# A change to a kernel

A Trainium2 kernel in Tile. Each change is traced through the code before it is run; then its result is given, and at the end why.

## The inputs

From the reference program:

~~~python
D_MODEL = 1024
BATCH = 1
SEQ = 1024
DEPTH = 1
DEC_BATCH = 8
DEC_SEQ = 1
PAST_LEN = 8192
PAGE_SIZE = 128
MIX_W = D_MODEL
POOL_W = MIX_W // 2
RWKV_W = MIX_W - POOL_W
POOL_WINDOWS = (2, 4, 8, 16)
N_POOL_GROUPS = len(POOL_WINDOWS)
POOL_GC = POOL_W // N_POOL_GROUPS
POOL_BUF = max(POOL_WINDOWS) - 1
HEAD_DIM = 64
N_HEADS = RWKV_W // HEAD_DIM
W_LORA = 64
A_LORA = 64
G_LORA = 128
SHIFT_W = 3 * RWKV_W + W_LORA + A_LORA + G_LORA
IN_W = POOL_W + SHIFT_W
D_FF = 4 * D_MODEL
RMS_EPS = 1e-6
GN_EPS = 64e-5
NORM_EPS = 1e-12
kernel_name = 'hymba_pool_rwkv7_decode_step'
_first_inputs = setup_inputs
_narrow_inputs = setup_inputs
~~~

The reference program's inputs, by name, type and shape:

~~~text
x_prompt: float32 [1, 1024, 1024]
x_sample: float32 [8, 1, 1024]
state_wkv: float32 [1, 8, 8, 64, 64]
state_shift: float32 [1, 8, 1, 1792]
state_pool: float32 [1, 8, 15, 512]
norm1_g: float32 [1, 1024]
w_in: float32 [1, 1024, 2304]
shift_mu: float32 [1, 1792]
pool_w: float32 [1, 4, 128, 128]
pool_scale: float32 [1, 512]
w0: float32 [1, 512]
w_lora_up: float32 [1, 64, 512]
a0: float32 [1, 512]
a_lora_up: float32 [1, 64, 512]
g_lora_up: float32 [1, 128, 512]
k_k: float32 [1, 512]
k_a: float32 [1, 512]
r_k: float32 [1, 8, 64]
ln_x_g: float32 [1, 512]
ln_x_b: float32 [1, 512]
w_out: float32 [1, 1024, 1024]
norm2_g: float32 [1, 1024]
w_up: float32 [1, 1024, 4096]
w_down: float32 [1, 4096, 1024]
norm_f_g: float32 [1024]
~~~

## The kernel

This version passes the check below.

~~~python
from contextlib import ExitStack
import numpy as np
import concourse.bass as bass
from concourse import mybir
F32 = mybir.dt.float32
F32R = mybir.dt.float32r
AF = mybir.ActivationFunctionType
ALU = mybir.AluOpType
AX = mybir.AxisListType
PSUM = bass.MemoryType.PSUM
DRAM = bass.MemoryType.DRAM
P = 128
D = 1024
NP = 1024
NDEC = 8
T = NP + NDEC
BLK = [(0, 512), (512, 260), (772, 260)]
SEG = [(0, 256), (256, 256), (512, 256), (768, 264)]
HALF = [(0, 512), (512, 520)]
KT = D // P
NJ = 14
BIG = 1.0e38
LEAD = 600
LEADX = 300
LEADS = 1000
LEADW = 0
LEADE = 200
LEADI = 500
LEADJ = 500
NMA = 4
NRKV = 2
NWR = 4
NWH = 6
NX = 2
QUEUE = 1
ORDER = """R0 S0 R1 S1 P00 I0 Q P01 C0 I1 P02 C1 R2 S2 R3 T S3 L I2 R4 C2 I3 R5 C3 S4 S5 I4 R6 C4 I5 R7 C5 S6 S7 I6 P10 C6 I7 P11 P12 D"""
NBV = 4
NSEG = 4
V_G1, V_MU, V_PS, V_A0, V_KK, V_KA, V_RK, V_LG, V_LB, V_G2, V_GF, V_W0 = 0, 8, 22, 26, 30, 34, 38, 42, 46, 50, 58, 66
NVEC = 70
C_ID, C_MS, C_BO, C_CJ, C_ON, C_D = 0, 128, 256, 384, 512, 640
C_RC = C_D + 520
NCONST = C_RC + 64
def shape_constants():
    c = np.zeros((P, NCONST), np.float32)
    p = np.arange(P)
    s = p % 64
    c[:, C_ID:C_ID + 128] = np.eye(P)
    t = np.arange(64)
    c[:, C_MS:C_MS + 64] = s[:, None] < t[None, :]
    c[:, C_MS + 64:C_MS + 128] = s[:, None] <= t[None, :]
    same = (p[:, None] // 64) == (p[None, :] // 64)
    c[:, C_BO:C_BO + 128] = same
    c[:, C_CJ:C_CJ + 128] = np.eye(P) - same / 64.0
    c[:, C_ON:C_ON + 128] = 1.0
    c[:, C_D:C_D + 520] = np.arange(520) % 65 > 0
    for g, w in enumerate((2, 4, 8, 16)):
        c[:, C_RC + 16 * g:C_RC + 16 * g + 16] = 1.0 / np.minimum(w, np.arange(16) + 1)
    return c
class Unit:
    def __init__(self, hp, half):
        self.hp, self.half = hp, half
        self.nm = f"{hp}_{half}"
class Block:
    def __init__(self, n):
        self.q, self.b = n // 2 % 2, n % 2 + 2 * (n // 4)
        self.nm = f"{self.q}_{self.b}"
        self.U, self.AR, self.RB, self.BKT = {}, {}, {}, {}
def build(nc, tc, I, O, dbg=None):
    with ExitStack() as ctx:
        _build(ctx, nc, tc, I, O, dbg or {})
def _build(ctx, nc, tc, I, O, dbg):
    V, A, PE, SY, GP = nc.vector, nc.scalar, nc.tensor, nc.sync, nc.gpsimd
    def f32(ap):
        return ap.bitcast(F32)
    def act(out, in_, func=AF.Copy, bias=0.0, scale=1.0, **k):
        A.activation(out, in_, func, bias=bias, scale=scale, **k)
    def open_pool(stack, name, bufs=1, **k):
        return stack.enter_context(tc.tile_pool(name=name, bufs=bufs, **k))
    R = (slice(0, 64), slice(64, 128))
    QM = (A, GP, SY)[QUEUE]
    A.preload_act_table_set("natural_log_exp_and_others")
    cp = open_pool(ctx, "const")
    wp = open_pool(ctx, "weights")
    ps_d = open_pool(ctx, "psd", 2, space=PSUM)
    ps_m = open_pool(ctx, "psm", 2, space=PSUM)
    dr = open_pool(ctx, "scratch", space=DRAM)
    mix_d = [[dr.tile([P, HALF[i][1]], F32, name=f"mix{k}_{i}") for i in range(2)] for k in range(KT)]
    cst = cp.tile([P, NCONST], F32, name="cst")
    vec = cp.tile([P, NVEC], F32, name="vec")
    SY.dma_start(vec, I["vecs"])
    ident = cst[:, C_ID:C_ID + 128]
    MS = cst[:, C_MS:C_MS + 128]
    BO = cst[:, C_BO:C_BO + 128]
    CJ = cst[:, C_CJ:C_CJ + 128]
    ON = cst[:, C_ON:C_ON + 128]
    DM = cst[:, C_D:C_D + 520]
    col = lambda base, i: vec[:, base + i:base + i + 1]
    sm = cp.tile([P, 4], F32, name="sm")
    for i, v in enumerate((1e-6, 1e-12, 64e-5, -0.5)):
        V.memset(sm[:, i:i + 1], v)
    EPS6, EPS12, EPSG, MHALF = (sm[:, i:i + 1] for i in range(4))
    ona = cp.tile([P, 26], F32, name="ona")
    omu, oka, na0, nw0 = ona[:, 0:14], ona[:, 14:18], ona[:, 18:22], ona[:, 22:26]
    V.tensor_scalar(omu, vec[:, V_MU:V_MU + 14], -1.0, 1.0, ALU.mult, ALU.add)
    V.tensor_scalar(oka, vec[:, V_KA:V_KA + 4], -1.0, 1.0, ALU.mult, ALU.add)
    V.tensor_scalar(nw0, vec[:, V_W0:V_W0 + 4], -1.0, None, ALU.mult)
    V.tensor_scalar(na0, vec[:, V_A0:V_A0 + 4], -1.0, None, ALU.mult)
    def rstd(out, ps, ms, tmp):
        act(ms, ps, AF.Identity, bias=EPS6, scale=1.0 / D)
        act(tmp, ms, AF.Ln)
        act(out, tmp, AF.Exp, scale=-0.5)
        V.tensor_tensor(tmp, out, out, op=ALU.mult)
        V.scalar_tensor_tensor(tmp, tmp, -0.5, ms, ALU.mult, ALU.mult)
        V.scalar_tensor_tensor(out, tmp, 1.5, out, ALU.add, ALU.mult)
    def sigm(out, in_, bias, scale, last_bias=0.0):
        act(out, in_, AF.Exp, bias=bias, scale=scale)
        V.tensor_scalar(out, out, BIG, None, ALU.min)
        act(out, out, AF.Ln, bias=1.0)
        act(out, out, AF.Exp, scale=-1.0, bias=last_bias)
    def weights(src, into=None):
        out = []
        n = int(np.prod(src.shape[1:]))
        for o in range(0, n, 512):
            w = min(512, n - o)
            raw = wp.tile([P, 512], F32, tag="wr", name="wr", bufs=NWR)
            if len(src.shape) > 2:
                GP.dma_start(raw.rearrange("p (m c) -> p m c", c=P), src)
            else:
                GP.dma_start(raw[:, :w], src[:, o:o + w])
            if into:
                h, l = into
            else:
                h = wp.tile([P, 512], F32R, tag="wh", name="wh", bufs=NWH)
                l = wp.tile([P, 512], F32R, tag="wl", name="wl", bufs=NWH)
            with tc.high_priority(offset=LEADW):
                act(h[:, :w], raw[:, :w])
                V.tensor_tensor(l[:, :w], raw[:, :w], f32(h[:, :w]), op=ALU.subtract)
            out += [(h[:, c:c + P], l[:, c:c + P]) for c in range(0, w, P)]
        return out
    def gemm(ps, w, ops):
        n = 3 * len(ops)
        i = 0
        for (h, l), (mh, ml) in zip(w, ops):
            for lhs, rhs in ((h, mh), (h, ml), (l, mh)):
                PE.matmul(ps, lhs, rhs, start=i == 0, stop=i == n - 1)
                i += 1
    st_left, st_x, st_s = ExitStack(), ExitStack(), ExitStack()
    zp = open_pool(st_left, "zp", reuse_waits="tile")
    rcp = open_pool(st_left, "rcp", reuse_waits="tile")
    ps_c = open_pool(st_left, "psc", 1, space=PSUM)
    pcs = ps_c.tile([P, 512], F32, name="pcs")
    ps_i = open_pool(st_left, "psi", 1, space=PSUM)
    ps_y = open_pool(st_left, "psy", 2, space=PSUM)
    s1 = open_pool(st_s, "s1", reuse_waits="tile")
    pp = open_pool(st_x, "pp", side="right", reuse_waits="tile")
    xp = open_pool(st_x, "xp", side="right", reuse_waits="tile")
    big = lambda nm, t="u0": pp.tile([P, 536], F32, tag="p" + t, name=nm)
    X = {}
    def token_block(b):
        c0, n = SEG[b]
        xh = xp.tile([P, KT, 264], F32R, tag="xh", name=f"xh{b}", bufs=NX)
        xl = xp.tile([P, KT, 264], F32R, tag="xl", name=f"xl{b}", bufs=NX)
        rs = xp.tile([P, 264], F32, tag="rs", name=f"rs{b}", bufs=NX)
        X[b] = (xh, xl, rs)
        acc = big(f"acc{b}", "f" if b % 2 else "e")[:, :512].rearrange("p (k t) -> p k t", k=2)
        raw = []
        def parts(k):
            if b == 0:
                xr = big(f"xr{b}_{k}", ("u0", "u1", "d0", "d1")[k // 2])
            elif b == 1:
                xr = s1.tile([P, 512 if k > 2 else 520], F32, tag=("w", "a", "t", "kk")[k // 2], name=f"xr{b}_{k}")
            else:
                xr = wp.tile([P, 512], F32, tag="wr", name=f"xr{b}_{k}", bufs=NWR)
            xr = xr[:, :512].rearrange("p (k t) -> p k t", k=2)
            raw.append(xr)
            SY.dma_start(xr, I["xT"][:, k:k + 2, c0:c0 + 256])
            for i in range(2):
                x, g, h = xr[:, i, :], col(V_G1, k + i), xh[:, k + i, :256]
                act(h, x, scale=g)
                V.scalar_tensor_tensor(xl[:, k + i, :256], x, g, f32(h), ALU.mult, ALU.subtract)
        def square(k):
            xr = raw[k // 2]
            if k:
                act(xr, xr, AF.Square)
                V.tensor_tensor(acc, acc, xr, op=ALU.add)
            else:
                act(acc, xr, AF.Square)
        for k in range(0, KT, 2):
            parts(k)
            if b > 1:
                square(k)
            if b == 0 and k == 2:
                yield
        yield
        if b < 2:
            for k in range(0, KT, 2):
                square(k)
        ss = (ps_i if b < 2 else ps_d).tile([P, 512], F32, tag="i" if b < 2 else "d", name=f"ss{b}")
        for i in range(2):
            PE.matmul(ss[:, :256], ON, acc[:, i, :], start=i == 0, stop=i == 1)
        if b == 3:
            xd, xg = (s1.tile([P, KT, NDEC], F32, tag=x, name=f"xd{x}") for x in ("t", "kk"))
            SY.dma_start(xd, I["xT"][:, :, NP:])
            V.tensor_tensor(xg, xd, vec[:, V_G1:V_G1 + 8].unsqueeze(2).to_broadcast([P, KT, NDEC]), op=ALU.mult)
            act(xh[:, :, 256:264], xg)
            V.tensor_tensor(xl[:, :, 256:264], xg, f32(xh[:, :, 256:264]), op=ALU.subtract)
            V.tensor_tensor(xg, xd, xd, op=ALU.mult)
            V.tensor_reduce(xd[:, 0, :], xg.rearrange("p k b -> p b k"), axis=AX.X, op=ALU.add)
            PE.matmul(ss[:, 256:264], ON, xd[:, 0, :], start=True, stop=True)
        ms, t = (s1.tile([P, 264], F32, tag="pr", name=f"{x}{b}", bufs=3) for x in ("ms", "tt"))
        with tc.high_priority(offset=LEADX if b > 1 else 0):
            rstd(rs[:, :n], ss[:, :n], ms[:, :n], t[:, :n])
        yield
    def project_block(m, w, b, use):
        n = SEG[b][1]
        first = m == 17 and b < 2
        ps = (ps_y if first else ps_d).tile([P, 512], F32, tag="y" if first else "d", name=f"pj{m}_{b}")
        gemm(ps[:, :n], w, [(X[b][0][:, k, :n], X[b][1][:, k, :n]) for k in range(KT)])
        with tc.high_priority(offset=LEADE):
            use(b, n, ps, X[b][2])
    ahead, late = {}, {}
    def project(m, half, use):
        w = ahead.pop(m, None) or weights(I["w_in"][m])
        for b in (2 * half, 2 * half + 1):
            if b in late:
                with tc.high_priority(offset=LEADX):
                    next(late.pop(b))
            project_block(m, w, b, use)
    tailU = zp.tile([P, 4, 23], F32, name="tailU")
    tailS = zp.tile([P, NJ, 9], F32, name="tailS")
    prevT = zp.tile([P, NJ, NDEC], F32, name="prevT")
    carry = zp.tile([P, NJ], F32, name="carry")
    def shifted(j, half, out):
        mu = col(V_MU, j)
        def use(b, n, ps, rs):
            l0 = 256 * (b % 2)
            pr = s1.tile([P, 264], F32, tag="pr", name=f"pr{j}_{b}", bufs=3)
            V.tensor_tensor(pr[:, :n], ps[:, :n], rs[:, :n], op=ALU.mult)
            act(out[:, l0:l0 + n], pr[:, :n], scale=omu[:, j:j + 1])
            d = out[:, l0 + 1:l0 + 256]
            V.scalar_tensor_tensor(d, pr[:, 0:255], mu, d, ALU.mult, ALU.add)
            if b:
                d = out[:, l0:l0 + 1]
                V.scalar_tensor_tensor(d, carry[:, j:j + 1], mu, d, ALU.mult, ALU.add)
            if b < 3:
                act(carry[:, j:j + 1], pr[:, 255:256])
            else:
                d = out[:, l0 + 256:l0 + 264]
                V.scalar_tensor_tensor(d, prevT[:, j, :], mu, d, ALU.mult, ALU.add)
                act(tailS[:, j, :], pr[:, 255:264])
        project(4 + j, half, use)
    wup, aup, lol = (zp.tile([P, 512], F32R, name=x) for x in ("wup", "aup", "lol"))
    glu = zp.tile([P, 512], F32, name="glu")
    Zt = {}
    def low_rank(half):
        n = HALF[half][1]
        z0 = big(f"z0{half}", "f")
        zw, za = (zp.tile([P, 520], F32R, tag=x, name=f"{x}{half}") for x in ("zw", "za"))
        z1 = zp.tile([P, 520], F32, tag="z1", name=f"z1{half}", bufs=2)
        shifted(12, half, z0)
        shifted(13, half, z1)
        sigm(z0[0:64, :n], z0[0:64, :n], 0.0, 2.0)
        V.tensor_scalar(z0[0:64, :n], z0[0:64, :n], -2.0, 1.0, ALU.mult, ALU.add)
        for z, r, q in ((zw, R[0], R[1]), (za, R[1], R[0])):
            act(z[r, :n], z0[r, :n])
            V.tensor_tensor(z[q, :n], z0[r, :n], f32(z[r, :n]), op=ALU.subtract)
        sigm(z1[:, :n], z1[:, :n], 0.0, -1.0)
        Zt[half] = (zw, za, z1)
    def lora_up(ps, w, hp, z, r, cs):
        hcol = slice(hp * P, (hp + 1) * P)
        PE.matmul(ps, w[:, hcol], z[:, cs], start=True, stop=False)
        PE.matmul(ps, lol[r, hcol], z[r, cs], start=False, stop=True)
    dvec = zp.tile([P, 4, 5, NDEC], F32, name="dvec")
    rocol = zp.tile([P, 4, NDEC], F32, name="rocol")
    def rkv(U):
        U.k, U.r, U.v = (s1.tile([P, 520], F32, tag=x, name=f"{x}{U.nm}", bufs=NRKV) for x in "krv")
        for t, base in ((U.k, 4), (U.r, 0), (U.v, 8)):
            shifted(base + U.hp, U.half, t)
    Sf = [zp.tile([P, 2, 64], F32, name=f"Sf{q}") for q in range(2)]
    blocks = [Block(n) for n in range(8)]
    def stage1(U):
        hp, nm = U.hp, U.nm
        zw, za, _ = Zt[U.half]
        r3 = lambda x: x.rearrange("p (c t) -> p c t", t=64)
        tmp = lambda x, w=512: s1.tile([P, w], F32, tag=x, name=f"{x}{nm}")
        psm = lambda x: ps_m.tile([P, 512], F32, tag="m", name=f"{x}{nm}")
        k, r, v = U.k[:, :512], U.r[:, :512], U.v[:, :512]
        if U.half:
            for q, src in ((2, U.k), (3, U.r), (4, U.v)):
                act(dvec[:, hp, q, :], src[:, 512:520])
        pw = psm("pw")
        lora_up(pw, wup, hp, zw, R[0], slice(0, 512))
        w, a = tmp("w", 520), tmp("a", 520)
        w3 = w.rearrange("p (c t) -> p c t", t=65)
        V.memset(w3[:, :, 0:1], 0.0)
        sigm(w3[:, :, 1:65], r3(pw), nw0[:, hp:hp + 1], -1.0, MHALF)
        V.tensor_tensor_scan(w, DM, w, 0.0, ALU.mult, ALU.add)
        pa = psm("pa")
        lora_up(pa, aup, hp, za, R[1], slice(0, 512))
        sigm(a[:, :512], pa, na0[:, hp:hp + 1], -1.0)
        t, kk = tmp("t"), tmp("kk")
        act(t, k, AF.Square, scale=col(V_KK, hp))
        pk = psm("pk")
        PE.matmul(pk, BO, t, start=True, stop=True)
        act(t, pk, AF.Ln, bias=EPS12)
        act(t, t, AF.Exp, scale=-0.5)
        V.scalar_tensor_tensor(kk, k, col(V_KK, hp), t, ALU.mult, ALU.mult)
        V.scalar_tensor_tensor(t, kk, -1.0, a[:, :512], ALU.mult, ALU.mult)
        act(a[:, :512], a[:, :512], AF.Identity, bias=oka[:, hp:hp + 1], scale=col(V_KA, hp))
        V.tensor_tensor(k, k, a[:, :512], op=ALU.mult)
        U.bv = rcp.tile([P, 512], F32, tag="bv", name=f"bv{nm}", bufs=NBV)
        V.scalar_tensor_tensor(U.bv, r, col(V_RK, hp), k, ALU.mult, ALU.mult)
        pb = psm("pb")
        PE.matmul(pb, BO, U.bv, start=True, stop=True)
        V.tensor_tensor(U.bv, pb, v, op=ALU.mult)
        act(a, w, AF.Exp)
        act(w, w, AF.Exp, scale=-1.0)
        Ep, Em = (x.rearrange("p (c t) -> p c t", t=65) for x in (w, a))
        for i in range(2):
            cc, ls = slice(4 * i, 4 * i + 4), slice(256 * i, 256 * i + 256)
            nm = f"{hp}_{2 * U.half + i}"
            u, pair = hp % 2, hp // 2 + 2 * U.half
            B = blocks[2 * pair + i]
            B.U[u] = U
            if u == 0:
                B.AA = rcp.tile([P, 8 * 64 + 16], F32, tag="AA", name=f"AA{B.nm}", bufs=2)
                GP.memset(B.AA[:, 512:], 0.0)
                B.gam = rcp.tile([P, 2, 4], F32, tag="gam", name=f"gam{B.nm}", bufs=4)
            act(B.gam[:, u], Ep[:, cc, 64])
            A3 = B.AA[:, 256 * u:256 * u + 256].rearrange("p (c t) -> p c t", t=64)
            seg = u + 2 * i if pair % 2 else 2 * u + i
            AR, RB, BKT = B.AR[u], B.RB[u], B.BKT[u] = ARs[seg], RBs[seg], BKTs[seg]
            for h in range(2):
                rr = R[h]
                V.tensor_tensor(AR[rr, :, 0, h, :], r3(kk[rr, ls]), Ep[rr, cc, 0:64], op=ALU.mult)
                V.tensor_tensor(AR[rr, :, 1, h, :], r3(U.r[rr, ls]), Ep[rr, cc, 1:65], op=ALU.mult)
                V.tensor_tensor(BK[rr, :, h, :], r3(t[rr, ls]), Em[rr, cc, 1:65], op=ALU.mult)
                V.tensor_tensor(BK[rr, :, 1 - h, :], r3(U.k[rr, ls]), Em[rr, cc, 1:65], op=ALU.mult)
            scs = [ps_m.tile([P, 4, 128], F32, tag="m", name=f"sc{nm}_{h}") for h in range(2)]
            for c in range(4):
                for h in range(2):
                    PE.matmul(scs[h][:, c, :], BK[R[h], c, :, :], AR[R[h], c, :, h, :], start=True, stop=True)
            for h in range(2):
                rr, ro = R[h], R[1 - h]
                psc = scs[h]
                act(A3[rr], psc[rr, :, 0:64])
                V.tensor_tensor(RB[:, :, h, :], psc[:, :, 64:128], MS[:, 64:128].unsqueeze(1).to_broadcast([P, 4, 64]),
                                op=ALU.mult)
                V.tensor_tensor(AR[ro, :, 0, h, :], psc[ro, :, 0:64], MS[ro, 0:64].unsqueeze(1).to_broadcast([64, 4, 64]),
                                op=ALU.mult)
            pt = ps_m.tile([P, 4, 128], F32, tag="m", name=f"bkt{nm}")
            for c in range(4):
                PE.transpose(pt[:, c, :], BK[:, c, :, :].rearrange("p a t -> p (a t)"), ident)
            act(BKT.rearrange("p c h t -> p c (h t)"), pt)
        if u:
            for i in range(2):
                token_rows(blocks[2 * pair + i])
    def token_rows(B):
        i = B.b % 2
        B.SV = rcp.tile([P, 4, 2, 2, 64], F32, tag="SV", name=f"SV{B.nm}", bufs=2)
        S2 = B.SV.rearrange("p (c e) u h t -> p c e u h t", e=2)
        pv = ps_m.tile([P, 2, 2, 128], F32, tag="m", name=f"vt{B.nm}")
        for u in range(2):
            for c in range(2):
                PE.transpose(pv[:, c, u, :], B.U[u].v[:, 256 * i + 128 * c:256 * i + 128 * c + 128], ident)
        for h in range(2):
            for e in range(2):
                act(S2[R[1 - h], :, e, :, h, :], pv[R[e], :, :, 64 * h:64 * h + 64])
    ARs = [rcp.tile([P, 4, 2, 2, 64], F32, name=f"AR{i}") for i in range(NSEG)]
    RBs = [rcp.tile([P, 4, 2, 64], F32, name=f"RB{i}") for i in range(NSEG)]
    BKTs = [rcp.tile([P, 4, 2, 64], F32, name=f"BKT{i}") for i in range(NSEG)]
    BK = rcp.tile([P, 4, 2, 64], F32, name="BK")
    for t in ARs:
        for h in range(2):
            GP.memset(t[R[1 - h], :, 1, h, :], 0.0)
    Xs = rcp.tile([64, 272], F32, name="Xs")
    Es = rcp.tile([64, 16, 48], F32, name="Es")
    TTs = [rcp.tile([P, 8, 2, 64], F32, name=f"TT{i}") for i in range(2)]
    blk_d = [dr.tile([32 * 2080], F32, name=f"blk{i}") for i in range(2)]
    inv_d = [dr.tile([8, 4, 32, 64], F32, name=f"inv{i}") for i in range(2)]
    parity = [0]
    def inverse_setup():
        V.memset(Xs, 0.0)
        for t in range(16):
            V.memset(Xs[:, 17 * t:17 * t + 1], 1.0)
        V.memset(Es, 0.0)
        for t in TTs:
            V.memset(t, 0.0)
        for d in inv_d:
            SY.dma_start(d[:, :, 16:32, 32:64].rearrange("c g i k -> (c g) i k"), Es[0:32, :, 0:32])
    def inverse(B):
        i2 = parity[0]
        parity[0] = 1 - i2
        blk, inv, TT = blk_d[i2], inv_d[i2], TTs[i2]
        AA = B.AA[:, 0:512].rearrange("p (c t) -> p c t", t=64)
        Dg = rcp.tile([64, 272], F32, tag="Dg", name=f"Dg{B.nm}")
        tm = rcp.tile([64, 512], F32, tag="tm", name=f"tm{B.nm}")
        tw = rcp.tile([64, 64], F32, tag="tw", name=f"tw{B.nm}")
        for h in range(2):
            SY.dma_start(blk.rearrange("(c h q) -> h q c", c=8, h=2)[h, 0:4096].rearrange("(r k) c -> r c k", k=64), AA[R[h]])
        for j in range(2):
            q = slice(16 * j, 16 * j + 16)
            SY.dma_start(Dg[32 * j:32 * j + 32, 0:256].rearrange("p (i k) -> p i k", k=16),
                         blk.rearrange("(b q) -> b q", q=2080)[:, 0:2048].rearrange("b (i k) -> b i k", k=64)[:, q, q])
        with tc.high_priority(offset=LEADI):
            m = 1
            while m < 16:
                nb = 8 // m
                def quarter(x, r, c):
                    o = 16 * m * r + m * c
                    x = x.rearrange("p (b q) -> p b q", b=nb)[:, :, o:o + 16 * m]
                    return x.rearrange("p b (i c) -> p b i c", c=16)[:, :, :, 0:m]
                L, X21 = quarter(Dg, 0, 1), quarter(Xs, 1, 0)
                if m == 1:
                    V.tensor_copy(X21, L)
                else:
                    W = tw[:, :8 * m].rearrange("p (b i j) -> p b i j", b=nb, i=m)
                    for l, r, out in ((L.rearrange("p b k i -> p b i k"), quarter(Xs, 0, 0), W),
                                      (quarter(Xs, 1, 1), W, X21)):
                        if m == 2:
                            pr = tm[:, :32].rearrange("p (k b i j) -> p k b i j", k=2, b=nb, i=2)
                            for k in range(2):
                                V.tensor_tensor(pr[:, k], l[:, :, :, k].unsqueeze(3).to_broadcast([64, nb, 2, 2]),
                                                r[:, :, k].unsqueeze(2).to_broadcast([64, nb, 2, 2]), op=ALU.mult)
                            V.tensor_tensor(out, pr[:, 0], pr[:, 1], op=ALU.add)
                            continue
                        pr = tm[:, :8 * m * m].rearrange("p (b i j k) -> p b i j k", b=nb, i=m, j=m)
                        for q in range(nb):
                            V.tensor_tensor(pr[:, q], l[:, q].unsqueeze(2).to_broadcast([64, m, m, m]),
                                            r[:, q].rearrange("p k j -> p j k").unsqueeze(1).to_broadcast([64, m, m, m]),
                                            op=ALU.mult)
                        V.tensor_reduce(out, pr, axis=AX.X, op=ALU.add)
                m *= 2
            X = Xs[:, 0:256].rearrange("p (t s) -> p t s", s=16)
            XT = X.rearrange("p t s -> p s t")
            act(Es[0:32, :, 0:16], XT[0:32])
            act(Es[32:64, :, 16:32], XT[32:64])
            act(Es[0:32, :, 32:48], X[0:32])
            act(Es[32:64, :, 32:48], XT[32:64])
            fl = lambda x: x.rearrange("c g i k -> (c g) i k")
            SY.dma_start(fl(inv[:, :, 0:16, 0:48]), Es[0:32])
            SY.dma_start(fl(inv[:, :, 16:32, 0:32]), Es[32:64, :, 0:32])
            SY.dma_start(fl(inv[:, :, 0:16, 48:64]), Es[32:64, :, 32:48])
            TX = rcp.tile([P, 8, 64], F32, tag="TX", name=f"TX{B.nm}")
            SY.dma_start(TX, inv.rearrange("c g r k -> (g r) c k"))
        with tc.high_priority(offset=LEADJ):
            pi = ps_i.tile([P, 512], F32, tag="i", name=f"pi{B.nm}")
            pz, pv = (pi[:, 128 * q:128 * q + 128].rearrange("p (c k) -> p c k", k=16) for q in range(2))
            p2 = pi[:, 256:512].rearrange("p (c k) -> p c k", k=32)
            for c in range(8):
                for g in range(4):
                    q = 64 * c + 32 * (g % 2) + 16
                    PE.matmul(pz[32 * g:32 * g + 32, c, :], B.AA[32 * g:32 * g + 16, q:q + 32],
                              TX[32 * g:32 * g + 16, c, 32:48], start=True, stop=True)
            Z = rcp.tile([P, 8, 16], F32, tag="Z", name=f"Z{B.nm}")
            act(Z, pz)
            for c in range(8):
                for g in range(4):
                    r = slice(32 * g, 32 * g + 16)
                    PE.matmul(pv[r, c, :], Z[r, c, :], TX[r, c, 48:64], start=True, stop=True)
            for g in range(4):
                r = slice(32 * g, 32 * g + 16)
                act(TX[r, :, 16:32], pv[r])
            XB = rcp.tile([P, 8, 32], F32, tag="Dg", name=f"XB{B.nm}")
            V.transpose(XB, TX[:, :, 0:32])
            Z2 = rcp.tile([P, 8, 32], F32, tag="tm", name=f"Z2{B.nm}")
            RQ = [(slice(64 * h, 64 * h + 32), slice(64 * h + 32, 64 * h + 64)) for h in range(2)]
            for c in range(8):
                for r, q in RQ:
                    PE.matmul(p2[q, c, :], AA[r, c, 32:64], XB[r, c, :], start=True, stop=True)
            for r, q in RQ:
                act(Z2[q], p2[q])
            for c in range(8):
                for r, q in RQ:
                    PE.matmul(p2[r, c, :], Z2[q, c, :], TX[q, c, 0:32], start=True, stop=True)
            for r, q in RQ:
                h = r.start // 64
                act(TT[r, :, h, 0:32], TX[r, :, 0:32])
                act(TT[q, :, h, 32:64], TX[q, :, 0:32])
                act(TT[r, :, h, 32:64], p2[r])
        B.TT = TT
    def chain(B):
        i, half = B.b % 2, B.b // 2
        SV, TT, Sq = B.SV, B.TT, Sf[B.q]
        for h in range(2):
            if B.b == 0:
                GP.memset(SV[R[h], 0, :, h, :], 0.0)
            else:
                act(SV[R[h], 0, :, h, :], Sq[R[h]])
        pyp = [ps_y.tile([P, 512], F32, tag="y", name=f"py{B.nm}_{u}") for u in range(2)]
        py = [x.rearrange("p (c h t) -> p c h t", h=2, t=64) for x in pyp]
        pq, pa = (pcs[:, o:o + 256].rearrange("p (u h t) -> p u h t", u=2, t=64) for o in (0, 256))
        pu = pa
        for c in range(4):
            gn = f"{B.nm}_{c}"
            gam = [B.gam[:, u, c:c + 1] for u in range(2)]
            sg = rcp.tile([P, 2, 2, 64], F32, tag="sg", name=f"sg{gn}", bufs=2)
            for u in range(2):
                PE.matmul(pq[:, u], B.AR[u][:, c, 0, :, :], SV[:, c, u], start=True, stop=True)
                PE.matmul(py[u][:, c, :, :], SV[:, c, u], B.AR[u][:, c, 1, :, :], start=True, stop=False)
            Q = rcp.tile([P, 2, 2, 64], F32, tag="Q", name=f"Q{gn}", bufs=1)
            act(Q, pq)
            for u in range(2):
                PE.matmul(pa[:, u], TT[:, 4 * u + c, :, :], Q[:, u], start=True, stop=True)
            for u in range(2):
                act(sg[:, u], SV[:, c, u], scale=gam[u])
            for h in range(2):
                act(SV[R[h], c, :, h, :], pa[R[h], :, h, :])
            for u in range(2):
                PE.matmul(pu[:, u], B.BKT[u][:, c, :, :], SV[:, c, u], start=True, stop=True)
            for u in range(2):
                PE.matmul(py[u][:, c, :, :], SV[:, c, u], B.RB[u][:, c, :, :], start=False, stop=True)
            for h in range(2):
                for u in range(2):
                    dst = Sq[R[h], u, :] if c == 3 else SV[R[h], c + 1, u, h, :]
                    V.scalar_tensor_tensor(dst, pu[R[h], u, h, :], gam[u][R[h]], sg[R[h], u, h, :], ALU.mult, ALU.add)
        ys, q = (rcp.tile([P, 2, 256], F32, tag=x, name=f"{x}{B.nm}") for x in ("ys", "q"))
        for u in range(2):
            for h in range(2):
                act(ys[R[h], u].rearrange("p (c t) -> p c t", t=64), py[u][R[h], :, h, :])
        fl = lambda x: x.rearrange("p u t -> p (u t)")
        pm, pv = pyp
        PE.matmul(pm, CJ, fl(ys), start=True, stop=True)
        act(fl(q), pm, AF.Square)
        PE.matmul(pv, BO, fl(q), start=True, stop=True)
        act(fl(q), pv, AF.Ln, bias=EPSG, scale=1.0 / 64)
        act(fl(q), fl(q), AF.Exp, scale=-0.5)
        V.tensor_tensor(fl(ys), pm, fl(q), op=ALU.mult)
        ts = slice(256 * i, 256 * i + 256)
        for u in range(2):
            hp = 2 * B.q + u
            PE.matmul(pm[:, 256 * u:256 * u + 256], glu[:, hp * P:(hp + 1) * P], Zt[half][2][:, ts], start=True, stop=True)
        for u in range(2):
            hp = 2 * B.q + u
            out = ys[:, u]
            V.scalar_tensor_tensor(out, out, col(V_LG, hp), B.U[u].bv[:, ts], ALU.mult, ALU.add)
            V.scalar_tensor_tensor(out, out, col(V_LB, hp), pm[:, 256 * u:256 * u + 256], ALU.add, ALU.mult)
            QM.dma_start(mix_d[4 + hp][half][:, ts], out)
            if B.b == 3:
                QM.dma_start(O["wkv_p"][hp], Sq[:, u, :])
    def decode(dp):
        zw, za, z1 = Zt[1]
        bc4 = lambda x: x.unsqueeze(2).to_broadcast([P, 4, 8])
        v4 = lambda base: bc4(vec[:, base:base + 4])
        bc = lambda x: x.unsqueeze(2).to_broadcast([P, 8, 64])
        da, dq, dk, dw, dy = (dp.tile([P, 4, 8], F32, tag=x, name=x) for x in ("da", "dq", "dk", "dw", "dy"))
        r2 = dp.tile([P, 4, 8, 2], F32, tag="r2", name="r2")
        i2 = dp.tile([P, 64], F32, tag="i2", name="i2")
        kk, b1, k, r, v = (dvec[:, :, q, :] for q in range(5))
        fl = lambda x: x.rearrange("p g b -> p (g b)")
        V.tensor_tensor(i2, ident[:, 0:64], ident[:, 64:128], op=ALU.add)
        V.memset(r2, 0.0)
        S = []
        for hp in range(4):
            S.append(dp.tile([P, 8, 64], F32, tag="S", name=f"dS{hp}", bufs=2))
            SY.dma_start(S[hp], I["state_wkvT"][:, hp])
        pt, pw = (ps_m.tile([P, 512], F32, tag="m", name=x) for x in ("pad", "pwd"))
        o4 = lambda c: pt[:, c:c + 32].rearrange("p (g b) -> p g b", b=8)
        for hp in range(4):
            lora_up(pt[:, 8 * hp:8 * hp + 8], aup, hp, za, R[1], slice(512, 520))
        for hp in range(4):
            lora_up(pw[:, 8 * hp:8 * hp + 8], wup, hp, zw, R[0], slice(512, 520))
        V.tensor_tensor(da, o4(0), v4(V_A0), op=ALU.add)
        sigm(da, da, 0.0, -1.0)
        V.tensor_tensor(dw, pw[:, 0:32].rearrange("p (g b) -> p g b", b=8), v4(V_W0), op=ALU.add)
        sigm(dw, dw, 0.0, -1.0, MHALF)
        act(dw, dw, AF.Exp, scale=-1.0)
        V.tensor_tensor(dk, k, v4(V_KK), op=ALU.mult)
        V.tensor_tensor(dq, dk, dk, op=ALU.mult)
        PE.matmul(pt[:, 64:96], BO, fl(dq), start=True, stop=True)
        act(dq, o4(64), AF.Ln, bias=EPS12)
        act(dq, dq, AF.Exp, scale=-0.5)
        V.tensor_tensor(kk, dk, dq, op=ALU.mult)
        V.tensor_tensor(b1, kk, da, op=ALU.mult)
        V.tensor_tensor(da, da, v4(V_KA), op=ALU.mult)
        V.tensor_tensor(da, da, bc4(oka), op=ALU.add)
        V.tensor_tensor(k, k, da, op=ALU.mult)
        V.tensor_tensor(dq, r, k, op=ALU.mult)
        V.tensor_tensor(dq, dq, v4(V_RK), op=ALU.mult)
        PE.matmul(pt[:, 128:160], BO, fl(dq), start=True, stop=True)
        V.tensor_tensor(rocol, o4(128), v, op=ALU.mult)
        for h in range(2):
            act(r2[R[h], :, :, h], r[R[h]])
        yield
        for hp in range(4):
            q5 = lambda q: dvec[:, hp, q, :]
            W, X2, T2 = (dp.tile([P, 8, 64], F32, tag=x, name=f"{x}{hp}") for x in ("dW", "dX", "dT"))
            pa, pv = (ps_m.tile([P, 512], F32, tag="m", name=f"{x}{hp}") for x in ("dpa", "dpv"))
            p3 = lambda x: x.rearrange("p (b v) -> p b v", v=64)
            f2 = lambda x: x.rearrange("p b v -> p (b v)")
            V.tensor_tensor(W, S[hp], bc(q5(0)), op=ALU.mult)
            PE.matmul(pa, BO, f2(W), start=True, stop=True)
            for b in range(8):
                act(X2[:, b, :], i2, scale=q5(4)[:, b:b + 1])
            PE.matmul(pv, BO, f2(X2), start=True, stop=True)
            for b in range(8):
                act(S[hp][:, b, :], S[hp][:, b, :], scale=dw[:, hp, b:b + 1])
            V.tensor_tensor(T2, p3(pa), bc(q5(1)), op=ALU.mult)
            V.tensor_tensor(S[hp], S[hp], T2, op=ALU.subtract)
            V.tensor_tensor(W, p3(pv), bc(q5(2)), op=ALU.mult)
            V.tensor_tensor(S[hp], S[hp], W, op=ALU.add)
            for b in range(8):
                PE.matmul(pa[0:64, 2 * b:2 * b + 2], S[hp][:, b, :], r2[:, hp, b, :], start=True, stop=True)
            for h in range(2):
                act(dy[R[h], hp, :], pa[0:64, 0:16].rearrange("p (b h) -> p b h", h=2)[:, :, h])
            SY.dma_start(O["wkv_s"][:, hp], S[hp])
            yield
        pt = ps_m.tile([P, 512], F32, tag="m", name="ydT")
        PE.matmul(pt[:, 64:96], CJ, fl(dy), start=True, stop=True)
        act(dq, o4(64), AF.Square)
        PE.matmul(pt[:, 128:160], BO, fl(dq), start=True, stop=True)
        for hp in range(4):
            PE.matmul(pt[:, 192 + 8 * hp:200 + 8 * hp], glu[:, hp * P:(hp + 1) * P], z1[:, 512:520],
                      start=True, stop=True)
        act(dq, o4(128), AF.Ln, bias=EPSG, scale=1.0 / 64)
        act(dq, dq, AF.Exp, scale=-0.5)
        V.tensor_tensor(da, o4(64), dq, op=ALU.mult)
        V.tensor_tensor(da, da, v4(V_LG), op=ALU.mult)
        V.tensor_tensor(da, da, rocol, op=ALU.add)
        V.tensor_tensor(da, da, v4(V_LB), op=ALU.add)
        V.tensor_tensor(da, da, o4(192), op=ALU.mult)
        for hp in range(4):
            SY.dma_start(mix_d[4 + hp][1][:, 512:520], da[:, hp, :])
    poold = zp.tile([P, 4, NDEC], F32, name="poold")
    ucar = zp.tile([P, 4, 16], F32, name="ucar")
    def pool_rows():
        sp = big("sp")
        SY.dma_start(sp[:, :480], I["state_poolT"])
        for g, win in enumerate((2, 4, 8, 16)):
            V.tensor_reduce(poold[:, g, :], sp[:, 120 * g:120 * g + 120].rearrange("p (b r) -> p b r", r=15)[:, :, 16 - win:15],
                            axis=AX.X, op=ALU.add)
        QM.dma_start(O["pool_s"], I["state_pool"][:, 1:15, :])
    def pool_group(g, half):
        win = 2 << g
        u, d = big(f"u{g}_{half}", f"u{g % 2}"), big(f"d{g}_{half}", f"d{g % 2}")
        e = d if g == 0 else big(f"e{g}_{half}", "e")
        if half:
            act(u[:, 0:16], ucar[:, g, :])
        else:
            GP.memset(u[:, 0:16], 0.0)
        def use(b, n, ps, rs):
            l0 = 16 + 256 * (b % 2)
            V.tensor_tensor(u[:, l0:l0 + n], ps[:, :n], rs[:, :n], op=ALU.mult)
        w = weights(I["w_in"][g])
        for i in range(2):
            project_block(g, w, 2 * half + i, use)
            yield
        n = HALF[half][1]
        pw_sb = pp.tile([P, P], F32, tag="pw", name=f"pw{g}_{half}")
        GP.dma_start(pw_sb, I["pool_w"][g])
        if half:
            act(tailU[:, g, :], u[:, 16 + 497:16 + 520])
        else:
            act(ucar[:, g, :], u[:, 512:528])
        src, w, i, o = u, 1, g % 2, 1
        while w < win:
            dst = (d, e)[i]
            V.tensor_tensor(dst[:, o:528], src[:, o:528], src[:, o - w:528 - w], op=ALU.add)
            src, w, i = dst, 2 * w, 1 - i
            o += w
        c = 16
        if half:
            V.tensor_tensor(poold[:, g, :], poold[:, g, :], u[:, 528:536], op=ALU.add)
            V.scalar_tensor_tensor(d[:, 528:536], poold[:, g, :], 1.0 / win, u[:, 528:536], ALU.mult, ALU.subtract)
        else:
            V.tensor_tensor(d[:, 16:32], d[:, 16:32], cst[:, C_RC + 16 * g:C_RC + 16 * g + 16], op=ALU.mult)
            V.tensor_tensor(d[:, 16:32], d[:, 16:32], u[:, 16:32], op=ALU.subtract)
            c = 32
        V.scalar_tensor_tensor(d[:, c:528], d[:, c:528], 1.0 / win, u[:, c:528], ALU.mult, ALU.subtract)
        yield
        for o, w in ((0, 256), (256, n - 256)):
            ps = ps_m.tile([P, 512], F32, tag="m", name=f"po{g}_{half}_{o}")
            PE.matmul(ps[:, :w], pw_sb, d[:, 16 + o:16 + o + w], start=True, stop=True)
            act(d[:, 16 + o:16 + o + w], ps[:, :w], scale=col(V_PS, g))
        QM.dma_start(mix_d[g][half], d[:, 16:16 + n])
    groups = {}
    def pools(half, part):
        if part == 0:
            groups[half] = [pool_group(g, half) for g in range(4)]
        for g in ((0, 1, 0, 1, 0, 1), (2, 3, 2, 3, 0, 1, 2, 3), (2, 3))[part]:
            next(groups[half][g], None)
    def tails():
        QM.dma_start(O["tailU"], tailU)
        QM.dma_start(O["tailS"], tailS)
    units = [Unit(n % 4, n // 4) for n in range(8)]
    starts = [token_block(b) for b in range(2)]
    ahead[16] = weights(I["w_in"][16, :, 0:512])
    next(starts[0])
    ahead[16] += weights(I["w_in"][16, :, 512:])
    for t in starts:
        next(t)
    ahead[17] = weights(I["w_in"][17])
    SY.dma_start(cst, I["consts"])
    for t in starts:
        next(t)
    SY.dma_start(prevT, I["state_shiftT"])
    for w, r, src in ((wup, R[0], "w_lora_up"), (aup, R[1], "a_lora_up")):
        raw = wp.tile([P, 512], F32, tag="wr", name=f"r{src}", bufs=NWR)
        for q in R:
            SY.dma_start(raw[q], I[src])
        act(w, raw)
        V.tensor_tensor(lol[r], raw[r], f32(w[r]), op=ALU.subtract)
    SY.dma_start(glu, I["g_lora_up"])
    inverse_setup()
    low_rank(0)
    def lead_chain(B):
        with tc.high_priority(offset=LEAD):
            chain(B)
    def later_tokens():
        with tc.high_priority(offset=LEADX):
            late.update((b, token_block(b)) for b in (2, 3))
            next(late[2])
            ahead[16] = weights(I["w_in"][16])
            next(late[3])
    st_d = ExitStack()
    dec = []
    def decode_start():
        st_s.close()
        dec.append(decode(open_pool(st_d, "dp", reuse_waits="tile")))
        next(dec[0])
    calls = {"R": (rkv, units), "S": (stage1, units), "I": (inverse, blocks), "C": (lead_chain, blocks)}
    for c in ORDER.split():
        if c[0] in calls:
            call, of = calls[c[0]]
            call(of[int(c[1])])
        elif c[0] == "P":
            pools(int(c[1]), int(c[2]))
        else:
            {"Q": pool_rows, "T": later_tokens, "L": lambda: low_rank(1), "D": decode_start}[c]()
    dec = dec[0]
    tails()
    st_x.close()
    x1 = []
    def open_x1(half):
        c0, n = HALF[half]
        xq = open_pool(ctx, f"x1{half}", side="right", reuse_waits="tile")
        x1.append(xq.tile([P, KT, n], F32, name=f"x1{half}"))
        for k in range(0, KT, 4):
            SY.dma_start(x1[half][:, k:k + 4, :], I["xT"][:, k:k + 4, c0:c0 + n])
    def x1s(m, c, n):
        h = int(c >= 512)
        return x1[h][:, m, c - 512 * h:c - 512 * h + n]
    def mixed(op, k, half, bufs):
        n = HALF[half][1]
        raw = op.tile([P, n], F32, tag="mr", name=f"mr{k}_{half}", bufs=bufs)
        h = op.tile([P, n], F32R, tag="mh", name=f"mh{k}_{half}", bufs=8)
        l = op.tile([P, n], F32R, tag="ml", name=f"ml{k}_{half}", bufs=8)
        SY.dma_start(raw, mix_d[k][half])
        act(h, raw)
        V.tensor_tensor(l, raw, f32(h), op=ALU.subtract)
        return h, l
    def out_block(m, w, ops, half, o, q):
        c = HALF[half][0] + o
        ps = ps_d.tile([P, 512], F32, tag="d", name=f"mx{half}_{m}_{o}_{len(ops)}")
        gemm(ps[:, :q], w, [(h[:, o:o + q], l[:, o:o + q]) for h, l in ops])
        d = x1s(m, c, q)
        V.tensor_tensor(d, ps[:, :q], d, op=ALU.add)
    lead_chain(blocks[7])
    open_x1(0)
    with tc.tile_pool(name="opa", bufs=1, side="right", reuse_waits="tile") as op:
        ops = [mixed(op, k, 0, NMA) for k in range(KT)]
        for m in range(KT):
            out_block(m, weights(I["w_out"][m]), ops, 0, 0, 512)
            next(dec, None)
    open_x1(1)
    for _ in dec:
        pass
    st_d.close()
    st_left.close()
    hq = open_pool(ctx, "h2", reuse_waits="tile")
    h2 = [hq.tile([P, KT, T], F32R, tag=f"h2{x}", name=f"h2{x}") for x in "hl"]
    rs2 = hq.tile([P, T], F32, name="rs2")
    def square_sum(ps, m, c, n, acc, sq):
        act(sq if m else acc, x1s(m, c, n), AF.Square)
        if m:
            V.tensor_tensor(acc, acc, sq, op=ALU.add)
        if m == KT - 1:
            PE.matmul(ps[:, :n], ON, acc, start=True, stop=True)
    def norm2(c, n, tmp):
        for m in range(KT):
            x, h, g = x1s(m, c, n), h2[0][:, m, c:c + n], col(V_G2, m)
            act(h, x, scale=g)
            V.scalar_tensor_tensor(h2[1][:, m, c:c + n], x, g, f32(h), ALU.mult, ALU.subtract)
        ss = ps_m.tile([P, 512], F32, tag="m", name=f"ss2{c}")
        acc = tmp(f"acc2{c}")[:, :n]
        for m in range(KT):
            square_sum(ss, m, c, n, acc, m and tmp(f"sq2_{c}_{m}")[:, :n])
        rstd(rs2[:, c:c + n], ss[:, :n], tmp(f"ms2{c}")[:, :n], tmp(f"tt2{c}")[:, :n])
    ups = {}
    def up(f, w, b):
        if f not in ups:
            ups[f] = [mp.tile([P, T], F32R, tag=f"u{x}", name=f"u{x}{f}", bufs=6) for x in "hl"]
        uh, ul = ups[f]
        c, n = BLK[b]
        cs = slice(c, c + n)
        ps = ps_u.tile([P, 512], F32, tag="u", name=f"up{f}_{c}")
        gemm(ps[:, :n], w, [(h2[0][:, k, cs], h2[1][:, k, cs]) for k in range(KT)])
        u = tmp(f"u{f}_{c}")[:, :n]
        V.scalar_tensor_tensor(u, ps[:, :n], 0.0, rs2[:, cs], ALU.max, ALU.mult)
        V.tensor_tensor(u, u, u, op=ALU.mult)
        act(uh[:, cs], u)
        V.tensor_tensor(ul[:, cs], u, f32(uh[:, cs]), op=ALU.subtract)
    ps_u = open_pool(ctx, "psu", 4, space=PSUM)
    with tc.tile_pool(name="opb", bufs=1, reuse_waits="tile") as op:
        ops = [mixed(op, k, 1, 3) for k in range(KT - 1)]
        for m in range(KT):
            w = weights(I["w_out"][m, :, :(KT - 1) * P])
            for o in (0, 260):
                out_block(m, w, ops, 1, o, 260)
        norm2(0, 512, lambda x: op.tile([P, 512], F32, tag="n2", name=x, bufs=2))
        last = [mixed(op, KT - 1, 1, 3)]
        w7 = [w for m in (0, 4) for w in weights(I["w_out"][m:m + 4, :, (KT - 1) * P:].rearrange("m p c -> p m c"))]
        for m in range(KT):
            for o in (0, 260):
                out_block(m, w7[m:m + 1], last, 1, o, 260)
    mp = open_pool(ctx, "mlp", reuse_waits="tile")
    tmp = lambda x, t="u": mp.tile([P, 512], F32, tag=t, name=x, bufs=3 if t == "u" else 1)
    w = weights(I["w_up"][0])
    up(0, w, 0)
    for c, n in BLK[1:]:
        norm2(c, n, tmp)
    for b in (1, 2):
        up(0, w, b)
    def ups_of(f):
        w = weights(I["w_up"][f])
        for b in range(3):
            up(f, w, b)
    def down(g, m, b, w):
        c, n = BLK[b]
        ps = ps_d.tile([P, 512], F32, tag="d", name=f"dn{g}_{m}_{b}")
        gemm(ps[:, :n], w, [(ups[4 * g + j][0][:, c:c + n], ups[4 * g + j][1][:, c:c + n]) for j in range(4)])
        d = x1s(m, c, n)
        V.tensor_tensor(d, ps[:, :n], d, op=ALU.add)
    for f in range(1, 4):
        ups_of(f)
    for g in range(7):
        ups_of(4 * g + 4)
        for m in range(KT):
            w = weights(I["w_down"][g, m])
            for b in range(3):
                down(g, m, b, w)
        for f in range(4 * g + 5, 4 * g + 8):
            ups_of(f)
    w7 = [hq.tile([P, 8, 512], F32R, tag=f"h2{x}", name=f"w7{x}") for x in "hl"]
    ws = [weights(I["w_down"][7, m], None if m < 4 else [x[:, m, :] for x in w7]) for m in range(KT)]
    pending = []
    def final(b, m, rs):
        c, n = BLK[b]
        h = int(b > 0)
        d = x1s(m, c, n)
        V.scalar_tensor_tensor(d, d, col(V_GF, m), rs, ALU.mult, ALU.mult)
        k = 2 if b == 2 else 4
        if m % k == k - 1:
            o = c - 512 * h
            (A if m == 3 else SY).dma_start(O["yT"][:, m + 1 - k:m + 1, c:c + n], x1[h][:, m + 1 - k:m + 1, o:o + n])
    for b, (c, n) in enumerate(BLK):
        ss = ps_u.tile([P, 512], F32, tag="u", name=f"ss3{b}")
        acc = tmp(f"acc3{c}", "acc")[:, :n]
        for m in range(KT):
            down(7, m, b, ws[m])
            d = x1s(m, c, n)
            sq = tmp(f"sq3_{b}_{m}")[:, :n] if m else acc
            act(sq, d, AF.Square)
            if 0 < m < KT - 1:
                V.tensor_tensor(acc, acc, sq, op=ALU.add)
            if m > KT - 3:
                PE.matmul(ss[:, :n], ON, acc if m < KT - 1 else sq, start=m < KT - 1, stop=m == KT - 1)
            if pending and (b == 2 or m > 2):
                final(*pending.pop(0))
        if b == 2:
            for q in pending:
                final(*q)
            pending = []
        rs = mp.tile([P, 512], F32, tag="rs3", name=f"rs3{b}", bufs=2)[:, :n]
        rstd(rs, ss[:, :n], tmp(f"ms3{b}")[:, :n], tmp(f"tt3{b}")[:, :n])
        pending += [(b, m, rs) for m in range(KT)]
    for q in pending:
        final(*q)
OUTS = {
    "yT": (P, KT, T), "wkv_p": (4, P, 64), "tailS": (P, NJ, 9), "tailU": (P, 4, 23),
    "wkv_s": (P, 4, 8, 64), "pool_s": (8, 14, 512),
}
def layout(inp):
    g = lambda n: np.asarray(inp[n])
    cols = lambda n: g(n).reshape(-1, P).T
    tiles = lambda w: w.reshape(w.shape[0] // P, P, -1, P).transpose(2, 1, 0, 3)
    A = {}
    x = np.concatenate([g("x_prompt")[0], g("x_sample")[:, 0]])
    A["xT"] = x.T.reshape(KT, P, T).transpose(1, 0, 2)
    A["consts"] = shape_constants()
    A["vecs"] = np.concatenate([cols(n) for n in ("norm1_g", "shift_mu", "pool_scale", "a0", "k_k", "k_a", "r_k",
                                                  "ln_x_g", "ln_x_b", "norm2_g", "norm_f_g", "w0")], axis=1)
    A["w_in"] = tiles(g("w_in")[0]).reshape(18, P, D)
    A["w_out"] = tiles(g("w_out")[0]).reshape(8, P, D)
    A["w_up"] = tiles(g("w_up")[0]).reshape(32, P, D)
    A["w_down"] = g("w_down")[0].reshape(8, 4, P, 8, P).transpose(0, 3, 2, 1, 4).reshape(8, 8, P, 512)
    A["state_shiftT"] = g("state_shift")[0, :, 0].reshape(NDEC, NJ, P).transpose(2, 1, 0)
    A["state_pool"] = g("state_pool")[0]
    A["state_poolT"] = A["state_pool"].reshape(120, 4, P).transpose(2, 1, 0).reshape(P, 480)
    A["state_wkvT"] = g("state_wkv")[0].reshape(NDEC, 4, 2, 64, 64).transpose(2, 4, 1, 0, 3).reshape(P, 4, NDEC, 64)
    A["w_lora_up"] = g("w_lora_up")[0]
    A["a_lora_up"] = g("a_lora_up")[0]
    A["g_lora_up"] = g("g_lora_up")[0]
    A["pool_w"] = g("pool_w")[0]
    return {k: np.ascontiguousarray(v) for k, v in A.items()}
def program(A, dbg=()):
    import concourse.bacc as bacc
    import concourse.tile as tile
    nc = bacc.Bacc("TRN2", target_bir_lowering=False, num_devices=1)
    I = {n: nc.dram_tensor(f"in_{n}", a.shape, F32, kind="ExternalInput").ap() for n, a in A.items()}
    O = {n: nc.dram_tensor(f"out_{n}", s, F32, kind="ExternalOutput").ap() for n, s in OUTS.items()}
    G = {n: nc.dram_tensor(f"dbg_{n}", s, F32, kind="ExternalOutput").ap() for n, s in dbg}
    with tile.TileContext(nc) as tc:
        build(nc, tc, I, O, G)
    return nc
def kernel(**inputs):
    from concourse.bass_utils import run_bass_kernel_spmd as run
    A = layout(inputs)
    nc = program(A)
    r = run(nc, [{f"in_{n}": a for n, a in A.items()}], core_ids=[0]).results[0]
    return outputs({n: r[f"out_{n}"] for n in OUTS})
def outputs(o):
    y = o["yT"].transpose(2, 1, 0).reshape(T, D)
    rows = lambda t: t.transpose(2, 1, 0).reshape(t.shape[2], -1)
    shift, pool = rows(o["tailS"]), rows(o["tailU"])
    return (
        y[:NP].reshape(1, NP, D), y[NP:].reshape(NDEC, 1, D),
        o["wkv_p"].reshape(1, 1, 8, 64, 64).transpose(0, 1, 2, 4, 3),
        shift[0].reshape(1, 1, 1, NJ * P), pool[:15].reshape(1, 1, 15, 512),
        o["wkv_s"].reshape(2, 64, 4, NDEC, 64).transpose(3, 2, 0, 4, 1).reshape(1, NDEC, 8, 64, 64), shift[1:].reshape(1, 8, 1, NJ * P),
        np.concatenate([o["pool_s"], pool[15:, None]], axis=1)[None],
    )
~~~

## The check

Each version is built for the chip and then run in the instruction-level simulator with its race detector on. The run must end, and the outputs must be finite and agree with the reference within bounds. A version can fail by a data race, a semaphore race, a deadlock, NaN or inf, wrong values, a read of memory that it has not written, or a refusal by the build. The simulator fills memory that was never written with NaN and refuses most reads of bytes that still belong to an earlier tile. Tile gives a tile its slot at its first write; tiles of one tag take their slots in the order in which the code first writes them, while other ready work may be reordered; a deadlock over slots is found when the kernel is built. The race detector takes semaphore waits and drains, with what follows from them, as order. Queue order serves between TensorE's matmuls and transposes, except in the row-tile case below; on another engine it does not order a compute instruction's write after an earlier compute instruction's read, whatever the distance. It also counts as data races, when nothing orders them, two engines on one PSUM bank and 32-partition quadrant, reads included; two matmuls from different row tiles of one tiling mode into one bank and quadrant; and two Pool instructions in which different Q7 cores both read or both write the same 16 partitions, the cores being counted from each operand's start partition. A wait on an engine's compute instruction covers its earlier compute instructions. Most reads of SBUF or PSUM bytes last written under another tensor's name are refused, padding included.

## Change 1, to the kernel above

~~~diff
--- before.py
+++ after.py
@@ -209,7 +209,7 @@
             V.tensor_reduce(xd[:, 0, :], xg.rearrange("p k b -> p b k"), axis=AX.X, op=ALU.add)
             PE.matmul(ss[:, 256:264], ON, xd[:, 0, :], start=True, stop=True)
         ms, t = (s1.tile([P, 264], F32, tag="pr", name=f"{x}{b}", bufs=3) for x in ("ms", "tt"))
-        with tc.high_priority(offset=LEADX if b > 1 else 0):
+        with tc.high_priority(offset=LEADX if b == 2 else 0):
             rstd(rs[:, :n], ss[:, :n], ms[:, :n], t[:, :n])
         yield
     def project_block(m, w, b, use):
@@ -220,7 +220,19 @@
         with tc.high_priority(offset=LEADE):
             use(b, n, ps, X[b][2])
     ahead, late = {}, {}
+    def project_later():
+        ws = [ahead.pop(m) for m in (16, 17)]
+        for b in (2, 3):
+            next(late.pop(b))
+            if b == 2:
+                next(late[3])
+            for w, (m, use) in zip(ws, hold):
+                project_block(m, w, b, use)
+    hold = []
     def project(m, half, use):
+        if m > 15 and half:
+            hold.append((m, use))
+            return
         w = ahead.pop(m, None) or weights(I["w_in"][m])
         for b in (2 * half, 2 * half + 1):
             if b in late:
@@ -260,6 +272,8 @@
         z1 = zp.tile([P, 520], F32, tag="z1", name=f"z1{half}", bufs=2)
         shifted(12, half, z0)
         shifted(13, half, z1)
+        if half:
+            project_later()
         sigm(z0[0:64, :n], z0[0:64, :n], 0.0, 2.0)
         V.tensor_scalar(z0[0:64, :n], z0[0:64, :n], -2.0, 1.0, ALU.mult, ALU.add)
         for z, r, q in ((zw, R[0], R[1]), (za, R[1], R[0])):
@@ -712,7 +726,7 @@
             late.update((b, token_block(b)) for b in (2, 3))
             next(late[2])
             ahead[16] = weights(I["w_in"][16])
-            next(late[3])
+            ahead[17] = weights(I["w_in"][17])
     st_d = ExitStack()
     dec = []
     def decode_start():
@@ -733,9 +747,11 @@
     st_x.close()
     x1 = []
     def open_x1(half):
-        c0, n = HALF[half]
+        n = HALF[half][1]
         xq = open_pool(ctx, f"x1{half}", side="right", reuse_waits="tile")
         x1.append(xq.tile([P, KT, n], F32, name=f"x1{half}"))
+    def load_x1(half):
+        c0, n = HALF[half]
         for k in range(0, KT, 4):
             SY.dma_start(x1[half][:, k:k + 4, :], I["xT"][:, k:k + 4, c0:c0 + n])
     def x1s(m, c, n):
@@ -760,6 +776,7 @@
     open_x1(0)
     with tc.tile_pool(name="opa", bufs=1, side="right", reuse_waits="tile") as op:
         ops = [mixed(op, k, 0, NMA) for k in range(KT)]
+        load_x1(0)
         for m in range(KT):
             out_block(m, weights(I["w_out"][m]), ops, 0, 0, 512)
             next(dec, None)
@@ -804,6 +821,7 @@
     ps_u = open_pool(ctx, "psu", 4, space=PSUM)
     with tc.tile_pool(name="opb", bufs=1, reuse_waits="tile") as op:
         ops = [mixed(op, k, 1, 3) for k in range(KT - 1)]
+        load_x1(1)
         for m in range(KT):
             w = weights(I["w_out"][m, :, :(KT - 1) * P])
             for o in (0, 260):
~~~

### Trace

1. The diff, hunk by hunk.
 - `token_block`: the `rstd` of block 3 loses its priority offset of LEADX. Buffers `ms`, `tt` (tag "pr") and `rs3` stay the same.
 - New `project_later`, list `hold`, and an early return in `project` for m = 16, 17 with half = 1. This touches weights 16 and 17 (tags "wr", "wh", "wl"), PSUM tag "d", and both late generators.
 - `low_rank(1)` calls `project_later` after the two `shifted` calls.
 - `later_tokens` no longer advances `late[3]`, and it loads `ahead[17]` as well.
 - `open_x1` only opens its pool and names the tile. `load_x1` issues the DMAs, after the `mixed` calls of "opa" and after the first seven of "opb".

2. Control flow by hand. `low_rank(0)` calls `shifted(12, 0, z0)`, so m = 16 and half = 0. The test `if m > 15 and half` is false, the old path runs, and `ahead.pop` consumes the first 16 and 17. In ORDER, `T` comes next, then `S3`, then `L`. `T` fills `late` with generators 2 and 3, advances 2 once, and refills `ahead[16]` and `ahead[17]`. No `rkv` or pool call stands between `T` and `L`, so nothing else pops `ahead` or tests `b in late` there.
 In `L`, `hold` becomes [(16, use12), (17, use13)], and `project_later` pops both weight lists. `zip` pairs them in the same order.

3. Generator stages. For b > 1 the mid-stage yield (`b == 0 and k == 2`) does not fire. The first `next` therefore runs four `parts` and four `square` and stops; the second runs `ss`, the decode columns and `rstd`. In `project_later`, b = 2 runs stage two of block 2, then `next(late[3])` runs stage one of block 3. At b = 3, `late.pop(3)` runs stage two. `X[3]` is set in stage one, before `project_block(m, w, 3, use)` reads it, and `rs3` is written in stage two, before `use` reads it. Afterwards `late` is empty, so R4 and the pool groups of half 1 find both blocks complete.

4. Does `carry` keep its order? For j = 12, `use` at b = 2 reads `carry[:, 12]` (left by block 1), then writes it from `pr[:, 255:256]`; at b = 3 it is read again. Column 13 does the same. Interchanging the loops places j = 13 between them, but that touches another column. z0 and z1 get columns 0..255 at b = 2 and 256..519 at b = 3, so all 520 are written before `sigm`. Values agree with the old order.

5. Weight slots. Each `weights` of [128, 1024] makes two "wr", two "wh" and two "wl" tiles. Weights 16 and 17 together hold 4 of the 6 "wh" and 4 of the 6 "wl" slots until block 3 has been projected. No other `weights` call occurs before that, so nothing starves; R4 comes later. "wr" has 4 slots. Its first writes go xr2 (four), w16 (two), w17 (two), xr3 (four), and each is released by its own split or square. None waits on the projections.

6. Tag "pf", one slot: could acc3 and z01 block each other? acc3 is first written by `act(acc, xr, AF.Square)` in stage one of block 3, which now stands before `project_block(16, w, 2, use)`, where z0 is first written. Hence acc3 takes the slot first, and z0 waits until `PE.matmul(ss[:, :256], ON, acc[:, i, :]...)` of block 3 is done, an instruction that stands later in the code. A cycle would need ss3 to depend on z0. The next step follows that.

7. Tag "d", two slots, first writes in order: ss2, pj16_2, pj17_2, ss3, pj16_3, pj17_3. pj17_2 takes the slot of ss2, free after the `act(ms, ps, ...)` of block 2. ss3 takes the slot of pj16_2, free after `V.tensor_tensor(pr[:, :n], ps[:, :n], rs[:, :n])`, which writes pr12_2 and not z0.
 Tag "pr", three slots: ms2, tt2, pr12_2, pr13_2, ms3, tt3, pr12_3, pr13_3. pr12_2 needs only a slot left by R3. pr13_2 and ms3 take those of ms2 and tt2, free after `rstd` of block 2. tt3 does need pr12_2 freed, hence z0 written, hence acc3 freed; but that needs only the ss3 matmuls, which precede `rstd` of block 3.
 So ss3's matmuls need acc3 complete, pj16_2 read, and TensorE past pj17_2, whose weights were split back in `T`. No z0 write is on the path. Even with the engines taken in strict code order, ScalarE stalled at z0's first write is released by TensorE, which needs nothing further from ScalarE. pj16_3 then takes pj17_2's slot, and pj17_3 takes ss3's after ms3. No cycle.

8. Slots of "xh", "xl", "rs" (2 each): block 3 replaces block 1. Its last readers are the half-0 projections, of which R3's are the final ones, and the pool groups of half 0 finished projecting in P00 and P01. All stand before `T`. Tag "pe" holds acc2 alone here, since the P1 groups come after `L`. xd and xg in s1 tags "t" and "kk" are still written after S3's tiles, as `S3` precedes `L`.

9. ss3 holds two start groups in one bank, columns 0..255 and 256..263. The Trainium skill's PSUM page says a first matmul clears written-bits over the bank but leaves data. Group one (two matmuls) is finished before the second starts and TensorE writes land in order, so no partial sum is overwritten.

10. x1. Is any x1 byte read before `load_x1`? x1[0] is first read in `out_block(..., 0, 0, 512)`, which follows `load_x1(0)`. x1[1] is first read by `out_block(..., 1, o, 260)`, which follows `load_x1(1)`; the opa loop uses c = 0 only, and the rest of `decode` does not name x1. The two DMAs, k = 0 and 4, cover all 8 k at widths 512 and 520. Pools are opened in the old order with the old sizes, so space is unchanged, and `reuse_waits="tile"` now attaches its waits at the later first write.
 Could the moved DMAs hang the SP queue? The `mixed` loads before them wait for `mix_d`, written by the chains, the pool groups and `decode`, none of which reads x1. In opa, tag "mr" (4 slots) is freed by the `act` and subtract of `mixed` itself; in opb the 3 slots are freed likewise. The x1 loads come after these and hold none of their slots.

11. Lower priority for the `rstd` of block 3 changes only timing; its operands and waits stay. No new operand form appears.

12. Weighing. The riskiest new ordering is acc3 taking the "pf" slot just ahead of z01, with its reader placed behind two projections of block 2. It is closed by `V.tensor_tensor(pr[:, :n], ps[:, :n], rs[:, :n], op=ALU.mult)`, which frees the PSUM slot for ss3 without touching z0. Nothing found leads to a fault, so the version is expected to pass, with a slot deadlock at the build as the residual risk.

Verdict before the run: it passes the check (chance of passing: 90 in 100).

### Result

The version passed the check.

## Why change 1 passed

A near version deadlocked:

~~~text
DeadlockException: Deadlock detected!
Tile u2_1_5849 (needed by I-5852, InstActivation from kernel.py::77) is waiting for a slot of tag 'pu0' of pool 'pp' (bufs=1); all of that tag's slots are held by u0_1_5444.
Tile pw1_1_5586 (needed by I-5587, InstDMACopy from kernel.py::665) is waiting for a slot of tag 'pw' of pool 'pp' (bufs=1); all of that tag's slots are held by pw0_1_5579.
Tile u3_1_5891 (needed by I-5894, InstActivation from kernel.py::77) is waiting for a slot of tag 'pu1' of pool 'pp' (bufs=1); all of that tag's slots are held by u1_1_5485.
[cut]
~~~

From that version to this one:

~~~diff
--- before.py
+++ after.py
@@ -210,5 +210,5 @@
             PE.matmul(ss[:, 256:264], ON, xd[:, 0, :], start=True, stop=True)
         ms, t = (s1.tile([P, 264], F32, tag="pr", name=f"{x}{b}", bufs=3) for x in ("ms", "tt"))
-        with tc.high_priority(offset=LEADX if b > 1 else 0):
+        with tc.high_priority(offset=LEADX if b == 2 else 0):
             rstd(rs[:, :n], ss[:, :n], ms[:, :n], t[:, :n])
         yield
@@ -222,9 +222,9 @@
     ahead, late = {}, {}
     def project_later():
-        ws = [ahead.pop(16), weights(I["w_in"][17])]
+        ws = [ahead.pop(m) for m in (16, 17)]
         for b in (2, 3):
-            with tc.high_priority(offset=LEADX):
-                for _ in late.pop(b):
-                    pass
+            next(late.pop(b))
+            if b == 2:
+                next(late[3])
             for w, (m, use) in zip(ws, hold):
                 project_block(m, w, b, use)
@@ -727,4 +727,5 @@
             next(late[2])
             ahead[16] = weights(I["w_in"][16])
+            ahead[17] = weights(I["w_in"][17])
     st_d = ExitStack()
     dec = []
~~~

The tightest place is tag "pf", which has one slot in pool `pp`. `acc3` and the second-half `z0` share it through `big(f"acc{b}", "f" if b % 2 else "e")` and `big(f"z0{half}", "f")`. `z0` keeps the slot until the copies and subtracts in `low_rank` that write `zw` and `za` have read it, which needs the projections of block 3. Those need `rs3`, which comes from `acc3`.

Tiles of one tag are first written in code order, so `acc3` must come first. The lines `if b == 2:` and `next(late[3])` put `act(acc, xr, AF.Square)` before `project_block(16, w, 2, use)`, where `use` first writes `z0`. `acc3` is then freed by the two `ON` matmuls into `ss3`, which do not wait for `z0`.

The near version ran all of block 3's generator at b = 3, after `z0` was written at b = 2. `acc3` then waited on `z0` and `z0` on `acc3`. The printed message shows `u2_1` waiting on `u0_1`, `pw1_1` on `pw0_1` and `u3_1` on `u1_1`. These are likely later consequences, since the half-1 pool groups also need block 3. The "pf" pair is not in the printed part.

In the kernel before the change `next(late[3])` in `later_tokens` gave the same protection. The rule is the check's slot order together with the code.

On a chip. No chip run of this version is shown, and a pass in the simulator leaves that open.

The trace in hindsight. Step 6 decided it, and step 7 followed the remaining dependencies. It found the "pf" slot and the order of `acc3` before `z01`, which is what the near version reverses.

Step 7 says "tt3 does need pr12_2 freed". Tag "pr" has three slots, and `pr13_2` holds one as well. Its release, which needs `z1` and not `z0`, would also serve, so `pr12_2` is one of two possible sources. The conclusion stands.

The result settles, for the build and simulator, the doubt left in step 12 about a slot deadlock, and the moved `load_x1` DMAs of step 10. No step rested on left-out lines.

To carry over. When a change reorders generator stages around projections, list the first writes of each single-slot tag in code order and check that the holder's release does not depend on a later tile of the same tag.
